# Transformer layer with convolution, S5, attention and routed top-2 experts

A Trainium2 kernel in Tile, and a series of changes to it. Each change is traced through the code, then its result is given.

The kernel runs one layer over 1024 tokens: mixer, attention, merge, a shared feed-forward part, routing, and 32 experts on blocks of 128 token slots. `route` leaves the token tables in `idx` and each block's expert and load flag and the number of blocks in `be`. `fetch(b)` works two blocks ahead: conditional DMAs on the sync queue bring weights into `wraw[b % 2]`, and a GpSimd gather brings token rows into `xg[b % 2]`. `block` splits weights and transposed tokens into high and low parts on ScalarE, VectorE and GpSimd, multiplies them on TensorE with `mm3`, and scatters the result into `yd`. Tile derives the waits from the code order of reads and writes, tags share a fixed number of slots or PSUM banks, and `tc.If` skips stretches past the block count.

## The inputs

The reference program's inputs, by name, type and shape:

~~~text
x: float32 [1, 1024, 1024]
c: float32 [1, 1024]
positions: int32 [1, 1024]
w_ada: float32 [1, 1024, 6144]
b_ada: float32 [1, 6144]
w_in: float32 [1, 1024, 5536]
conv_w: float32 [1, 3, 512]
ssm_a_re: float32 [1, 32, 64]
ssm_a_im: float32 [1, 32, 64]
ssm_b_re: float32 [1, 32, 64, 16]
ssm_b_im: float32 [1, 32, 64, 16]
ssm_c_re: float32 [1, 32, 16, 64]
ssm_c_im: float32 [1, 32, 16, 64]
ssm_d: float32 [1, 512]
ssm_log_dt: float32 [1, 32]
ssm_w_glu: float32 [1, 512, 1024]
q_norm: float32 [1, 256]
w_uq: float32 [1, 256, 768]
kv_norm: float32 [1, 128]
w_uk: float32 [1, 128, 512]
w_uv: float32 [1, 128, 512]
w_up_conv: float32 [1, 512, 1024]
w_up_ssm: float32 [1, 512, 1024]
w_up_attn: float32 [1, 512, 1024]
w_o: float32 [1, 1024, 1024]
ln_g: float32 [1, 2, 1024]
ln_b: float32 [1, 2, 1024]
router_w: float32 [1024, 32]
router_bias: float32 [32]
exp_w1: float32 [1, 32, 1024, 256]
exp_w3: float32 [1, 32, 1024, 256]
exp_w2: float32 [1, 32, 256, 1024]
shared_w1: float32 [1, 1024, 256]
shared_w3: float32 [1, 1024, 256]
shared_w2: float32 [1, 256, 1024]
~~~

## The kernel

This version passes the check below. Parts that the changes do not touch are left out, as marked.

~~~python
import math
from contextlib import ExitStack, nullcontext
import numpy as np
import concourse.bass as bass
import concourse.tile as tile
from concourse import mybir
from concourse.masks import make_identity
F32 = mybir.dt.float32
F32R = mybir.dt.float32r
BF = mybir.dt.bfloat16
I32 = mybir.dt.int32
AF = mybir.ActivationFunctionType
ALU = mybir.AluOpType
AX = mybir.AxisListType
PSUM = bass.MemoryType.PSUM
DRAM = bass.MemoryType.DRAM
D = 1024
S = 1024
NT = S // 128
KT = D // 128
H = 8
DK = 96
E = 32
BLK = 128
MAXB = 2 * S // BLK + E - 1
STRETCH = (0, 30, 32, 34, 38, MAXB)
ALPHA = 2.0 ** 0.25
LN_EPS = 1e-5
RMS_EPS = 1e-6
NEG = -1e30
MAGIC = 1.5 * 2.0 ** 23
def _parts(x, bits):
    out = []
    for _ in range(3):
        e = 2.0 ** (math.floor(math.log2(abs(x))) - bits + 1)
        out.append(math.floor(x / e) * e)
        x -= out[-1]
    return (*out, x)
PIO2 = _parts(math.pi / 2, 8)
INV_FREQ = np.float32(10000.0) ** (-np.arange(0, 32, 2, dtype=np.float32) / np.float32(32))
T_U, T_CQ, T_CKV, T_KR, T_CONV = 0, 4, 6, 7, 8
T_GC, T_GS, T_GA = 20, 28, 36
def bc(ap, axis, n):
    v = ap.unsqueeze(axis)
    shape = list(v.shape)
    shape[axis] = n
    return v.to_broadcast(shape)
class K:
    def __init__(self, tc, a, out, dbg=None, stop=None):
        self.tc, self.nc, self.a, self.out = tc, tc.nc, a, out
        self.dbg, self.stop = dbg or {}, stop
    def dump(self, name, ap):
        if name in self.dbg:
            self.nc.sync.dma_start(out=self.dbg[name], in_=ap)
    def ps(self, tag):
        return self.psum.tile([128, 512], F32, name="ps_" + tag, tag=tag, bufs=self.banks[tag])
    def banks_for(self, **banks):
        assert sum(banks.values()) <= 8
        if self.pst_ is not None:
            self.pst_.close()
        self.pst_ = self.ctx.enter_context(ExitStack())
        self.psum = self.pst_.enter_context(self.tc.tile_pool(name="psum", bufs=1, space=PSUM, reuse_waits="tile"))
        self.banks = banks
    def load(self, src, n=1024, pool=None):
        t = (pool or self.rawp).tile([128, 1024], F32, name="raw", tag="raw")
        self.nc.sync.dma_start(out=t[:, :n], in_=src)
        return t
    def split_into(self, hi, lo, src, hi_eng="act", lo_eng="dve"):
        nc = self.nc
        if hi_eng == "act":
            nc.scalar.copy(out=hi, in_=src)
        else:
            nc.vector.tensor_copy(out=hi, in_=src)
        e = nc.vector if lo_eng == "dve" else nc.gpsimd
        e.tensor_tensor(out=lo, in0=src, in1=hi.bitcast(F32), op=ALU.subtract)
    def split(self, src, n=1024, **kw):
        hi = self.whip.tile([128, 1024], F32R, name="whi", tag="whi")
        lo = self.whip.tile([128, 1024], F32R, name="wlo", tag="wlo")
        self.split_into(hi[:, :n], lo[:, :n], src[:, :n], **kw)
        return hi, lo
    def mm3(self, ps, wh, wl, xh, xl, first, last):
        mm = self.nc.tensor.matmul
        mm(ps, wl, xh, start=first, stop=False)
        mm(ps, wh, xl, start=False, stop=False)
        mm(ps, wh, xh, start=False, stop=last)
    def rsqrt(self, out, v, tmp, eps):
        nc = self.nc
        nc.vector.tensor_scalar(out=v, in0=v, scalar1=eps, scalar2=None, op0=ALU.add)
        nc.scalar.activation(out=out, in_=v, func=AF.Sqrt)
        nc.vector.reciprocal(out=out, in_=out)
        nc.vector.tensor_tensor(out=tmp, in0=out, in1=out, op=ALU.mult)
        nc.vector.tensor_tensor(out=tmp, in0=tmp, in1=v, op=ALU.mult)
        nc.vector.tensor_scalar(out=tmp, in0=tmp, scalar1=-0.5, scalar2=1.5, op0=ALU.mult, op1=ALU.add)
        nc.vector.tensor_tensor(out=out, in0=out, in1=tmp, op=ALU.mult)
    def proj(self, t, evac):
        raw = self.load(self.a["w_in"][t].rearrange("p k m -> p (k m)"))
        wh, wl = self.split(raw)
        for n in range(2):
            ps = self.ps("mm")
            for k in range(KT):
                self.mm3(ps, wh[:, k * 128:(k + 1) * 128], wl[:, k * 128:(k + 1) * 128],
                         self.hh[:, k, n * 512:(n + 1) * 512], self.hl[:, k, n * 512:(n + 1) * 512],
                         k == 0, k == KT - 1)
            evac(n, ps)
    def build(self):
        with ExitStack() as ctx:
            self.ctx = ctx
            tc = self.tc
            self.pst_ = None
            self.dram = ctx.enter_context(tc.tile_pool(name="dram", bufs=1, space=DRAM))
            self.cst = ctx.enter_context(tc.tile_pool(name="cst", bufs=1, reuse_waits="tile"))
            self.constants()
            dt = lambda n, shape: self.dram.tile(shape, F32, name=n)
            self.us, self.ys = dt("us", [512, S]), dt("ys", [512, S])
            self.cqd, self.krd = dt("cqd", [3, 128, S]), dt("krd", [64, S])
            self.sga, self.mgd = dt("sga", [KT, 128, S]), dt("mgd", [KT, 128, S])
            self.adad = dt("adad", [8, 512])
            self.x1d, self.h2d, self.yd = dt("x1d", [S, D]), dt("h2d", [S, D]), dt("yd", [2 * S, D])
            stream = ctx.enter_context(ExitStack())
            self.open_stream(stream, "right", 6, 2)
            if self.mixer() is False:
                return
            ost = ctx.enter_context(ExitStack())
            self.o = ost.enter_context(tc.tile_pool(name="opool", bufs=1, side="right", reuse_waits="tile")).tile([128, 4, S], F32, name="o")
            with tc.tile_pool(name="att", bufs=1, reuse_waits="tile") as self.att:
                self.banks_for(S=4, T=2, O=1, G=1)
                self.attention()
            if self.stop == "att":
                return
            wst = ctx.enter_context(ExitStack())
            mgp = wst.enter_context(tc.tile_pool(name="mgp", bufs=1, reuse_waits="tile"))
            self.mh = [mgp.tile([128, KT, 256], F32R, name=f"mh{c}") for c in range(4)]
            self.ml = [mgp.tile([128, KT, 256], F32R, name=f"ml{c}") for c in range(4)]
            with tc.tile_pool(name="mrp", bufs=1, reuse_waits="tile") as self.mrp:
                self.banks_for(up=6)
                self.merge()
            if self.stop == "merge":
                return
            ost.close()
            wop = wst.enter_context(tc.tile_pool(name="wop", bufs=1, reuse_waits="tile"))
            self.wo = []
            for k in range(KT):
                raw = self.load(self.a["w_o"][k])
                self.wo.append([wop.tile([128, D], F32R, name=f"wo{z}{k}") for z in "hl"])
                self.split_into(self.wo[k][0][:], self.wo[k][1][:], raw[:])
            stream.close()
            h2p = ctx.enter_context(tc.tile_pool(name="h2p", bufs=1, side="right", reuse_waits="tile"))
            self.h2 = [h2p.tile([128, D], F32, name=f"h2_{i}") for i in range(NT)]
            with tc.tile_pool(name="pst", bufs=1, reuse_waits="tile") as self.pst:
                self.banks_for(mm=6)
                self.post()
            wst.close()
            if self.stop == "post":
                return
            self.ffn(ctx)
    def open_stream(self, st, side, raws, parts):
        self.rawp = st.enter_context(self.tc.tile_pool(name="rawp", bufs=raws, side=side, reuse_waits="tile"))
        self.whip = st.enter_context(self.tc.tile_pool(name="whip", bufs=parts, side=side, reuse_waits="tile"))
    def constants(self):
        nc, cst = self.nc, self.cst
        self.ident = cst.tile([128, 128], F32, name="ident")
        make_identity(nc, self.ident[:])
        self.identb = cst.tile([128, 128], BF, name="identb")
        nc.vector.tensor_copy(out=self.identb[:], in_=self.ident[:])
        self.ones = cst.tile([128, 128], F32, name="ones")
        nc.vector.memset(self.ones[:], 1.0)
# ... lines 167 to 179 left out
    def mixer(self):
        tc, nc = self.tc, self.nc
        with ExitStack() as hs:
            hpool = hs.enter_context(tc.tile_pool(name="hpool", bufs=1, reuse_waits="tile"))
            self.hh = hpool.tile([128, KT, S], F32R, name="hh")
            self.hl = hpool.tile([128, KT, S], F32R, name="hl")
            with ExitStack() as st:
                self.adap = st.enter_context(tc.tile_pool(name="adap", bufs=1, reuse_waits="tile"))
# ... lines 188 to 191 left out
            with ExitStack() as st:
                self.qkv = st.enter_context(tc.tile_pool(name="qkv", bufs=1, reuse_waits="tile"))
                self.s5p = st.enter_context(tc.tile_pool(name="s5p", bufs=1, reuse_waits="tile"))
                with tc.tile_pool(name="s5t", bufs=1, reuse_waits="tile") as self.s5t:
# ... lines 196 to 203 left out
            with ExitStack() as st:
                self.brp = st.enter_context(tc.tile_pool(name="brp", bufs=1, reuse_waits="tile"))
# ... lines 206 to 209 left out
    def front(self):
        tc, nc, a = self.tc, self.nc, self.a
        cT = self.adap.tile([128, KT], F32, name="cT")
        nc.scalar.dma_start(out=cT[:], in_=a["c"])
        xs = []
        for i in range(NT):
            x = self.adap.tile([128, D], F32, name=f"x{i}")
            nc.scalar.dma_start(out=x[:], in_=a["x"][i * 128:(i + 1) * 128, :])
            xs.append(x)
        cs = self.adap.tile([128, KT], F32, name="cs")
        nc.scalar.activation(out=cs[:], in_=cT[:], func=AF.Sigmoid)
        nc.vector.tensor_tensor(out=cs[:], in0=cs[:], in1=cT[:], op=ALU.mult)
        condR = self.condR = self.cst.tile([128, KT, 32], F32, name="condR")
        nc.vector.tensor_copy(out=condR[:], in_=bc(cs[:], 2, 32))
        mv = self.adap.tile([128, NT, 2], F32, name="mv")
        for i in range(NT):
            bs = self.adap.tile([128, 2, 6], F32, name="bs", tag="bs", bufs=2)
# ... lines 227 to 229 left out
        rstd = self.adap.tile([128, NT], F32, name="rstd")
        tmp = self.adap.tile([128, NT], F32, name="rtmp")
        var = self.adap.tile([128, NT], F32, name="var")
# ... lines 233 to 237 left out
        row = self.adap.tile([128, 512], F32, name="adarow")
# ... lines 239 to 242 left out
        col = self.adap.tile([128, 16], F32, name="col")
# ... lines 244 to 247 left out
        for k in range(KT):
            for n in range(2):
# ... lines 250 to 253 left out
                ht = self.adap.tile([128, 512], F32, name="ht", tag="ht", bufs=3)
# ... lines 255 to 259 left out
    def exp_small(self, out, x, pool, shape, e):
        f = lambda n: pool.tile(shape, F32, name=n, tag="es_" + n)
        k, r, p = f("k"), f("r"), f("p")
        ki = pool.tile(shape, I32, name="ki", tag="es_ki")
# ... lines 264 to 279 left out
    def sincos(self, sin, cos, x, pool, shape, e):
        f = lambda n: pool.tile(shape, F32, name=n, tag="sc_" + n)
        g = lambda n: pool.tile(shape, I32, name=n, tag="sc_" + n)
# ... lines 283 to 321 left out
    def cmul(self, orr, oi, ar, ai, br, bi, tmp, e):
        e.tensor_tensor(out=orr, in0=ar, in1=br, op=ALU.mult)
        e.tensor_tensor(out=tmp, in0=ai, in1=bi, op=ALU.mult)
        e.tensor_tensor(out=orr, in0=orr, in1=tmp, op=ALU.subtract)
        e.tensor_tensor(out=oi, in0=ar, in1=bi, op=ALU.mult)
        e.tensor_tensor(out=tmp, in0=ai, in1=br, op=ALU.mult)
        e.tensor_tensor(out=oi, in0=oi, in1=tmp, op=ALU.add)
    def s5_params(self):
        nc, a, P = self.nc, self.a, self.s5p
        v = nc.vector
        f = lambda n, *s: P.tile([128, *s], F32, name=n)
        P2 = self.s5t
        t_ = lambda n, *s: P2.tile([128, *s], F32, name=n)
# ... lines 335 to 340 left out
        pos = P2.tile([128, 128], I32, name="pos")
# ... lines 342 to 357 left out
        self.ctab = self.qkv.tile([128, S], F32, name="ctab")
        nsn = t_("nsn", 128)
        v.tensor_scalar(out=nsn[:], in0=sn[:, 16:], scalar1=-1.0, scalar2=None, op0=ALU.mult)
        csd = self.csd = self.dram.tile([2, 32, S], F32, name="csd")
# ... lines 362 to 427 left out
    def proj_head(self):
        nc = self.nc
        for q in range(4):
            u = self.s5p.tile([128, 8, 128], F32, name="uq", tag="uq", bufs=2)
            def evac(n, ps, u=u):
                nc.scalar.copy(out=u[:, :, n * 64:(n + 1) * 64], in_=ps[:].rearrange("p (c j) -> p j c", j=8))
            self.proj(T_U + q, evac)
            nc.scalar.dma_start(out=self.us[q * 128:(q + 1) * 128, :], in_=u[:].rearrange("p j c -> p (j c)"))
        cq = self.qkv.tile([128, 3, S], F32, name="cq")
        for t in range(3):
            def evac(n, ps, t=t):
                nc.vector.tensor_copy(out=cq[:, t, n * 512:(n + 1) * 512], in_=ps[:])
            self.proj(T_CQ + t, evac)
        gain = self.qkv.tile([128, 3], F32, name="gain")
        nc.scalar.dma_start(out=gain[:], in_=self.a["qkv_norm"])
        half = lambda n: self.qkv.tile([128, 512], F32, name=n, tag=n)
# ... lines 444 to 458 left out
        def evac(n, ps):
            sl = slice(n * 512, (n + 1) * 512)
            t, k = half("nt1"), half("nt2")
            nc.vector.tensor_tensor(out=k[64:128, :], in0=ps[64:128, :], in1=self.ctab[64:128, sl], op=ALU.mult)
            nc.vector.tensor_tensor(out=t[64:128, :], in0=ps[0:64, :], in1=self.ctab[0:64, sl], op=ALU.mult)
            nc.vector.tensor_tensor(out=k[64:128, :], in0=k[64:128, :], in1=t[64:128, :], op=ALU.add)
            nc.scalar.dma_start(out=self.krd[:, sl], in_=k[64:128, :])
        self.proj(T_KR, evac)
    def s5_main(self):
        nc, P = self.nc, self.s5p
        v, gp = nc.vector, nc.gpsimd
        for q in range(4):
            f = lambda n, *s, bufs=1: P.tile([128, *s], F32, name=n, tag="q_" + n, bufs=bufs)
            pr = slice(4 * q, 4 * q + 4)
            X, G = f("X", 2, 4, 8, 16), f("G", 2, 4, 8, 16)
# ... lines 474 to 481 left out
            T = f("T", 2, 4, 128)
# ... lines 483 to 490 left out
            W = f("W", 2, 4, 128)
# ... lines 492 to 519 left out
            U = f("U", 8, 128, bufs=2)
# ... lines 521 to 561 left out
            Y = f("Y", 8, 128)
# ... lines 563 to 569 left out
    def up(self, src, m, hi, lo, evac):
        if m % 2 == 0:
            raw = self.load(src[m // 2].rearrange("p m k f -> p (m k f)"))
            self.upw = self.split(raw)
        wh, wl = (w[:, (m % 2) * 512:(m % 2 + 1) * 512] for w in self.upw)
        for n in range(2):
            ps = self.ps("up")
            sl = slice(n * 512, (n + 1) * 512)
            for k in range(4):
                ks = slice(k * 128, (k + 1) * 128)
                self.mm3(ps[:], wh[:, ks], wl[:, ks], hi[:, k, sl], lo[:, k, sl], k == 0, k == 3)
            evac(n, ps)
    def gate(self, t):
        sg = self.brp.tile([128, S], F32, name="sg", tag="sg", bufs=2)
        def evac(n, ps):
            self.nc.scalar.activation(out=sg[:, n * 512:(n + 1) * 512], in_=ps[:], func=AF.Sigmoid)
        self.proj(t, evac)
        return sg
    def branches(self):
# ... lines 589 to 593 left out
        for b in (1, 2):
            row = P.tile([128, 512], F32, name="row", tag="sg", bufs=2)
            self.ada_batch(b, row[:])
            nc.scalar.dma_start(out=self.adad[4 * b - 4:4 * b], in_=row[0:128:32, :])
        cw = P.tile([128, 4, 3], F32, name="cw")
        nc.scalar.dma_start(out=cw[:], in_=self.a["conv_w"])
        two = lambda: (P.tile([128, 4, S], F32R, name="ah", tag="ah"), P.tile([128, 4, S], F32R, name="al", tag="al"))
        ah, al = two()
        for t in range(4):
            gx = P.tile([128, S + 2], F32, name="gx", tag="sg", bufs=2)
            cv = P.tile([128, S], F32, name="cv", tag="cv", bufs=2)
            v.memset(gx[:, 0:2], 0.0)
            def evac_x(n, ps, gx=gx):
                nc.scalar.copy(out=gx[:, 2 + n * 512:2 + (n + 1) * 512], in_=ps[:])
            def evac_c(n, ps, gx=gx):
                sl = slice(2 + n * 512, 2 + (n + 1) * 512)
                v.tensor_tensor(out=gx[:, sl], in0=ps[:], in1=gx[:, sl], op=ALU.mult)
            def evac_b(n, ps, gx=gx, cv=cv, t=t):
                sl = slice(n * 512, (n + 1) * 512)
                w = lambda k: cw[:, t, k:k + 1]
                v.tensor_scalar(out=cv[:, sl], in0=gx[:, n * 512:n * 512 + 512], scalar1=w(0), scalar2=None, op0=ALU.mult)
                for k in (1, 2):
                    v.scalar_tensor_tensor(out=cv[:, sl], in0=gx[:, n * 512 + k:n * 512 + k + 512], scalar=w(k),
                                           in1=cv[:, sl], op0=ALU.mult, op1=ALU.add)
                v.tensor_tensor(out=cv[:, sl], in0=ps[:], in1=cv[:, sl], op=ALU.mult)
                self.split_into(ah[:, t, sl], al[:, t, sl], cv[:, sl])
# ... lines 620 to 622 left out
        mg = [P.tile([128, S], F32, name=f"mg{m}") for m in range(KT)]
        for m in range(KT):
            sg = self.gate(T_GC + m)
            def evac(n, ps, m=m, sg=sg):
                sl = slice(n * 512, (n + 1) * 512)
                v.tensor_tensor(out=mg[m][:, sl], in0=ps[:], in1=sg[:, sl], op=ALU.mult)
            self.up(self.a["w_up_conv"], m, ah, al, evac)
        gh, gl = two()
        for t in range(4):
            raw = self.load(self.ys[t * 128:(t + 1) * 128, :])
            g = P.tile([128, S], F32, name="cv", tag="cv", bufs=2)
# ... lines 634 to 636 left out
        z = P.tile([128, 4, S], F32, name="z")
# ... lines 638 to 640 left out
            def evac(n, ps, t=t, pv=pv):
                sl = slice(n * 512, (n + 1) * 512)
                nc.scalar.activation(out=z[:, t, sl], in_=ps[:], func=AF.Sigmoid)
                v.tensor_tensor(out=z[:, t, sl], in0=pv[n][:], in1=z[:, t, sl], op=ALU.mult)
# ... lines 645 to 650 left out
            def evac(n, ps, m=m, sg=sg):
                sl = slice(n * 512, (n + 1) * 512)
                v.tensor_tensor(out=sg[:, sl], in0=ps[:], in1=sg[:, sl], op=ALU.mult)
                nc.gpsimd.tensor_tensor(out=mg[m][:, sl], in0=mg[m][:, sl], in1=sg[:, sl], op=ALU.add)
            self.up(self.a["w_up_ssm"], m, zh, zl, evac)
            nc.scalar.dma_start(out=self.mgd[m], in_=mg[m][:])
    def attention(self):
        nc, P, a = self.nc, self.att, self.a
        v, act, pe = nc.vector, nc.scalar, nc.tensor
        f = lambda n, *s, dt=F32, **kw: P.tile([128, *s], dt, name=n, **kw)
# ... lines 661 to 688 left out
        krt = self.rawp.tile([128, S], F32, name="raw", tag="raw")
# ... lines 690 to 693 left out
        for h in range(H):
# ... lines 695 to 709 left out
            for c in range(4):
# ... lines 711 to 741 left out
                for kp in range(c + 1):
                    pt = self.ps("T")
                    for k2 in range(2):
                        ks = slice((2 * kp + k2) * 128, (2 * kp + k2 + 1) * 128)
                        for qi in range(2):
                            pe.transpose(pt[:, k2 * 256 + qi * 128:k2 * 256 + qi * 128 + 128], prob[qi][:, ks], self.ident[:])
                    ph = f("ph", 512, dt=F32R, tag="ph", bufs=3)
                    pl = f("pl", 512, dt=F32R, tag="pl", bufs=3)
                    self.split_into(ph[:], pl[:], pt[:])
                    for k2 in range(2):
                        kt = 2 * kp + k2
# ... lines 753 to 756 left out
    def merge(self):
        nc, P = self.nc, self.mrp
        v = nc.vector
        ah, al = P.tile([128, 4, S], F32R, name="oh"), P.tile([128, 4, S], F32R, name="ol")
        for t in range(4):
            self.split_into(ah[:, t], al[:, t], self.o[:, t])
        for m in range(KT):
            sg = P.tile([128, S], F32, name="sg2", tag="sg2", bufs=2)
            mg = P.tile([128, S], F32, name="mg2", tag="mg2", bufs=2)
            nc.scalar.dma_start(out=sg[:], in_=self.sga[m])
            nc.scalar.dma_start(out=mg[:], in_=self.mgd[m])
            def evac(n, ps, m=m, sg=sg, mg=mg):
                sl = slice(n * 512, (n + 1) * 512)
                v.tensor_tensor(out=sg[:, sl], in0=ps[:], in1=sg[:, sl], op=ALU.mult)
                nc.gpsimd.tensor_tensor(out=mg[:, sl], in0=mg[:, sl], in1=sg[:, sl], op=ALU.add)
                for c in range(2 * n, 2 * n + 2):
                    self.split_into(self.mh[c][:, m], self.ml[c][:, m], mg[:, c * 256:(c + 1) * 256])
            self.up(self.a["w_up_attn"], m, ah, al, evac)
        self.dump("mg2", self.mh[0][:].bitcast(F32))
    def row_bc(self, pool, name, src):
        t = pool.tile([128, D], F32, name=name)
        self.nc.scalar.dma_start(out=t[:], in_=src.partition_broadcast(128))
        return t
    def norm(self, out, x, pool):
        nc, v = self.nc, self.nc.vector
        bs = pool.tile([128, 2, 6], F32, name="nbs", tag="nbs", bufs=2)
        st = pool.tile([128, 8], F32, name="nst", tag="nst", bufs=2)
        for n in range(2):
            v.bn_stats(out=bs[:, n, :], in_=x[:, n * 512:(n + 1) * 512])
        v.bn_aggr(out=st[:, 0:2], in_=bs[:])
        self.rsqrt(st[:, 2:3], st[:, 1:2], st[:, 3:4], LN_EPS)
        v.tensor_scalar(out=out, in0=x, scalar1=st[:, 0:1], scalar2=st[:, 2:3], op0=ALU.subtract, op1=ALU.mult)
    def post(self):
        nc, P, a = self.nc, self.pst, self.a
        v, gp = nc.vector, nc.gpsimd
        ada = self.adad[:].rearrange("(z n) f -> z (n f)", n=2)
        g1, sh2, sc2 = (self.row_bc(P, n, ada[z:z + 1, :]) for n, z in (("g1", 0), ("sh2", 1), ("sc2", 2)))
        lg, lb = (self.row_bc(P, n, a[k][0:1, :]) for n, k in (("lg", "ln_g"), ("lb", "ln_b")))
        gp.tensor_scalar(out=sc2[:], in0=sc2[:], scalar1=1.0, scalar2=None, op0=ALU.add)
        for i in range(NT):
            x = P.tile([128, D], F32, name="xr", tag="xr", bufs=2)
            r = P.tile([128, D], F32, name="r", tag="r", bufs=2)
            nc.sync.dma_start(out=x[:], in_=a["x"][i * 128:(i + 1) * 128, :])
            c, ts = i // 2, slice((i % 2) * 128, (i % 2) * 128 + 128)
            for n in range(2):
# ... lines 802 to 810 left out
            gp.tensor_tensor(out=r[:], in0=r[:], in1=lb[:], op=ALU.add)
            nc.sync.dma_start(out=self.x1d[i * 128:(i + 1) * 128, :], in_=r[:])
            h2 = self.h2[i]
            self.norm(h2[:], r[:], P)
            v.tensor_tensor(out=h2[:], in0=h2[:], in1=sc2[:], op=ALU.mult)
            gp.tensor_tensor(out=h2[:], in0=h2[:], in1=sh2[:], op=ALU.add)
            nc.sync.dma_start(out=self.h2d[i * 128:(i + 1) * 128, :], in_=h2[:])
    def ffn(self, ctx):
        tc, nc, a = self.tc, self.nc, self.a
        v, gp, act, pe = nc.vector, nc.gpsimd, nc.scalar, nc.tensor
        rt = ctx.enter_context(tc.tile_pool(name="rt", bufs=1, reuse_waits="tile"))
        g2 = self.row_bc(rt, "g2", self.adad[:].rearrange("(z n) f -> z (n f)", n=2)[3:4, :])
        base = self.h2
        with ExitStack() as st:
            self.open_stream(st, "left", 4, 4)
            shp = st.enter_context(tc.tile_pool(name="shp", bufs=1, reuse_waits="tile"))
            self.banks_for(tr=2, lg=1, rt=1, mm=4)
            self.shared(rt, shp, base, g2)
        if self.stop == "shared":
            self.dump("wts", self.wts[:])
            self.dump("idx", self.idx[:])
            self.dump("be", self.be[:])
            for i in range(NT):
                self.dump(f"base{i}", base[i][:])
            return
        with ExitStack() as st:
            exq = st.enter_context(tc.tile_pool(name="exq", bufs=1, reuse_waits="tile"))
            self.banks_for(tr=2, th=1, h=2, y=3)
            self.experts(exq)
        self.open_stream(ctx, "left", 6, 1)
        with tc.tile_pool(name="fin", bufs=1, reuse_waits="tile") as fin:
            self.final(fin, base, g2)
    def shared(self, rt, P, base, g2):
        nc, a = self.nc, self.a
        v, gp, act, pe = nc.vector, nc.gpsimd, nc.scalar, nc.tensor
        rwh, rwl = (P.tile([128, KT, E], F32R, name=n) for n in ("rwh", "rwl"))
        raw = self.load(a["router_w"].rearrange("p k e -> p (k e)"), KT * E)
        fl = lambda t: t[:].rearrange("p k e -> p (k e)")
        self.split_into(fl(rwh), fl(rwl), raw[:, :KT * E])
        rbias = rt.tile([128, E], F32, name="rbias")
        act.dma_start(out=rbias[:], in_=a["router_bias"].partition_broadcast(128))
        th = P.tile([128, KT, S], F32R, name="th")
        tl = P.tile([128, KT, S], F32R, name="tl")
        s = rt.tile([128, NT, E], F32, name="s")
        for c in range(4):
            cs = slice(c * 256, (c + 1) * 256)
            for k in range(0, KT, 2):
                ps = self.ps("tr")
                for k2 in range(2):
                    for i in range(2):
                        pe.transpose(ps[:, k2 * 256 + i * 128:k2 * 256 + i * 128 + 128],
                                     self.h2[2 * c + i][:, (k + k2) * 128:(k + k2 + 1) * 128], self.ident[:])
                p3 = ps[:].rearrange("p (k t) -> p k t", k=2)
                self.split_into(th[:, k:k + 2, cs], tl[:, k:k + 2, cs], p3)
            ps = self.ps("lg")
            for k in range(KT):
                self.mm3(ps[0:E, 0:256], rwh[:, k], rwl[:, k], th[:, k, cs], tl[:, k, cs], k == 0, k == KT - 1)
            lt = P.tile([E, 256], F32, name="lt", tag="lt", bufs=2)
            v.tensor_copy(out=lt[:], in_=ps[0:E, 0:256])
# ... lines 870 to 874 left out
        hs = [P.tile([128, S], F32, name=f"hs{f}") for f in range(2)]
        for f in range(2):
            pa = []
            sgs = []
            for w in range(2):
                raw = self.load(a["sh13"][2 * f + w].rearrange("p k m -> p (k m)"))
                wh, wl = self.split(raw)
                for n in range(2):
                    sl = slice(n * 512, (n + 1) * 512)
                    ps = self.ps("mm")
                    for k in range(KT):
                        ks = slice(k * 128, (k + 1) * 128)
                        self.mm3(ps[:], wh[:, ks], wl[:, ks], th[:, k, sl], tl[:, k, sl], k == 0, k == KT - 1)
                    if w == 0:
                        act.activation(out=hs[f][:, sl], in_=ps[:], func=AF.Sigmoid)
                        v.tensor_tensor(out=hs[f][:, sl], in0=ps[:], in1=hs[f][:, sl], op=ALU.mult)
                    else:
                        v.tensor_tensor(out=hs[f][:, sl], in0=ps[:], in1=hs[f][:, sl], op=ALU.mult)
        hh = [self.split(hs[f]) for f in range(2)]
        w2 = [self.split(self.load(a["sh2w"][f])) for f in range(2)]
        for i in range(NT):
            x1 = self.load(self.x1d[i * 128:(i + 1) * 128, :])
# ... lines 897 to 905 left out
    def route(self, rt, P, s, rbias):
        nc = self.nc
        v, gp, pe = nc.vector, nc.gpsimd, nc.tensor
        f = lambda n, *sh, dt=F32, pool=P: pool.tile([128, *sh], dt, name=n)
        tt = lambda o, x, y, op: v.tensor_tensor(out=o, in0=x, in1=y, op=op)
        ts = lambda o, x, s1, s2, o0, o1=None: v.tensor_scalar(out=o, in0=x, scalar1=s1, scalar2=s2, op0=o0,
                                                              **({"op1": o1} if o1 is not None else {}))
        red = lambda o, x, op: v.tensor_reduce(out=o, in_=x, axis=AX.X, op=op)
        iot = f("iot", 128)
        gp.iota(iot[:], pattern=[[1, 128]], base=0, channel_multiplier=0, allow_small_or_imprecise_dtypes=True)
        pcol = f("pcol", 1)
        gp.iota(pcol[:], pattern=[[1, 1]], base=0, channel_multiplier=1, allow_small_or_imprecise_dtypes=True)
        hic = f("hic", 16)
        gp.iota(hic[:], pattern=[[1, 16]], base=0, channel_multiplier=0, allow_small_or_imprecise_dtypes=True)
        lt = f("ltri", 128, dt=BF)
        onesb = f("onesb", 128, dt=BF)
# ... lines 922 to 938 left out
        def first(oh, val, n, cand):
            red(mx[:], val, ALU.max)
            tt(cand, val, bc(mx[:], 2, n), ALU.is_equal)
            v.scalar_tensor_tensor(out=cand, in0=cand, scalar=-100.0, in1=bc(iot[:, :n], 1, NT), op0=ALU.mult, op1=ALU.add)
            red(mx[:], cand, ALU.min)
            ts(mx[:], mx[:], 100.0, None, ALU.add)
            tt(oh, bc(iot[:, :n], 1, NT), bc(mx[:], 2, n), ALU.is_equal)
# ... lines 946 to 953 left out
        first(oh[:, 1], sel[:], 32, cand[:])
        self.wts = f("wts", 2, NT, pool=rt)
        for k in range(2):
            tt(cand[:], oh[:, k], s[:], ALU.mult)
# ... lines 958 to 961 left out
        A = f("A", NT, 32, dt=BF)
# ... lines 963 to 968 left out
        for i in range(NT):
            pe.matmul(pr[:, i * 32:(i + 1) * 32], lt[:], A[:, i], start=True, stop=False)
            pe.matmul(pr[:, i * 32:(i + 1) * 32], onesb[:], Ac[:, i], start=False, stop=True)
        pe.matmul(pr[:, 256:288], onesb[:], Ac[:, NT], start=True, stop=True)
        nbi = f("nbi", 32, dt=I32)
        nb, be, bs = f("nb", 32), f("bend", 32), f("bst", 32)
        ts(nbi[:], pr[:, 256:288], float(BLK - 1), None, ALU.add)
        ts(nbi[:], nbi[:], 7, None, ALU.arith_shift_right)
        v.tensor_copy(out=nb[:], in_=nbi[:])
        one = f("one32", 32)
        v.memset(one[:], 1.0)
        v.tensor_tensor_scan(out=be[:], data0=one[:], data1=nb[:], initial=0.0, op0=ALU.mult, op1=ALU.add)
        tt(bs[:], be[:], nb[:], ALU.subtract)
        ts(bs[:], bs[:], float(BLK), None, ALU.mult)
        rk = f("rk", NT, 32)
        tt(rk[:], pr[:, 0:256].rearrange("p (i e) -> p i e", i=NT), bc(bs[:], 1, NT), ALU.add)
# ... lines 985 to 990 left out
        v.tensor_copy(out=di[:], in_=dst[:].rearrange("p k i -> p (k i)"))
        ts(dj[:], di[:], BLK - 1, None, ALU.bitwise_and)
        v.tensor_copy(out=rr[:], in_=dj[:])
        ts(dj[:], di[:], 7, None, ALU.arith_shift_right)
        v.tensor_copy(out=rb[:], in_=dj[:])
        hi_, hf = f("hfi", 1, dt=I32), f("hf", 2)
        ts(hi_[:], be[:, 31:32], 1.0, None, ALU.add)
        ts(hi_[:], hi_[:], 1, None, ALU.arith_shift_right)
        v.tensor_copy(out=hf[:, 0:1], in_=hi_[:])
# ... lines 1000 to 1002 left out
        R = f("R", 16, 128, dt=BF)
        B = f("B", 16, 3, MAXB, dt=BF)
        tt(R[:], bc(iot[:], 1, 16), bc(rr[:], 2, 128), ALU.is_equal)
        tt(B[:, :, 0], bc(iot[:, :MAXB], 1, 16), bc(rb[:], 2, MAXB), ALU.is_equal)
        tt(B[:, :, 1], B[:, :, 0], bc(hic[:], 2, MAXB), ALU.mult)
        ts(B[:, :, 2], B[:, :, 0], pcol[:], None, ALU.mult)
        pi = self.ps("rt")
        for j in range(16):
            pe.matmul(pi[:, :3 * MAXB], R[:, j], B[:, j].rearrange("p z b -> p (z b)"), start=j == 0, stop=j == 15)
        iv = f("iv", 3, MAXB)
        v.tensor_copy(out=iv[:], in_=pi[:, :3 * MAXB].rearrange("p (z b) -> p z b", z=3))
        self.idx = f("idx", 2, MAXB, dt=I32, pool=rt)
        pen, w = f("pen", MAXB), f("ivw", MAXB)
        ts(pen[:], iv[:, 0], -float(2 ** 20), float(2 ** 20), ALU.mult, ALU.add)
        tt(pen[:], pen[:], iv[:, 2], ALU.add)
# ... lines 1018 to 1021 left out
        v.tensor_copy(out=self.idx[:, 0], in_=w[:])
        self.be = f("be", 2 * MAXB + 1, dt=I32, pool=rt)
        cmp = f("cmp", MAXB, 32)
        pi_, odd, j = f("pi_", MAXB, dt=I32), f("odd", MAXB), f("pj", MAXB)
        v.tensor_copy(out=pi_[:], in_=iot[:, :MAXB])
        ts(pi_[:], pi_[:], 1, None, ALU.bitwise_and)
        v.tensor_copy(out=odd[:], in_=pi_[:])
        tt(j[:], iot[:, :MAXB], odd[:], ALU.subtract)
        ts(odd[:], odd[:], hf[:, 0:1], None, ALU.mult)
        v.scalar_tensor_tensor(out=j[:], in0=j[:], scalar=0.5, in1=odd[:], op0=ALU.mult, op1=ALU.add)
        tt(cmp[:], bc(be[:], 1, MAXB), bc(j[:], 2, 32), ALU.is_le)
        red(w[:], cmp[:], ALU.add)
        ts(w[:], w[:], float(E - 1), None, ALU.min)
        v.tensor_copy(out=self.be[:, :MAXB], in_=w[:])
        ld = f("ldf", MAXB)
        v.memset(ld[:], 1.0)
        tt(ld[:, 2:], w[:, 2:], w[:, :-2], ALU.not_equal)
        ts(j[:], iot[:, :MAXB], be[:, 31:32], None, ALU.is_lt)
        tt(ld[:], ld[:], j[:], ALU.mult)
        v.tensor_copy(out=self.be[:, MAXB:2 * MAXB], in_=ld[:])
        v.tensor_copy(out=self.be[:, 2 * MAXB:], in_=be[:, 31:32])
    def experts(self, P):
        tc, nc, a = self.tc, self.nc, self.a
        self.xg = [P.tile([128, D], F32, name=f"xg{i}") for i in range(2)]
        for x in self.xg:
            nc.gpsimd.memset(x[:], 0.0)
        self.wraw = [[P.tile([128, 2 * D], F32, name=f"wr{z}{q}") for q in range(3)] for z in range(2)]
        self.last_load = None
        nb = nc.values_load(self.be[0:1, 2 * MAXB:2 * MAXB + 1], min_val=0, max_val=MAXB)
        for b in range(2):
            self.fetch(b)
        for b0, b1 in zip(STRETCH, STRETCH[1:]):
            with tc.If(nb > b0) if b0 else nullcontext():
                self.last_load = None if b0 else self.last_load
                for b in range(b0, b1):
                    self.block(P, b)
    def fetch(self, b):
        nc = self.nc
        with ExitStack() as st:
            if self.last_load is not None:
                st.enter_context(self.tc.issue_after(self.last_load))
            e = nc.sync.value_load(self.be[0:1, b:b + 1], min_val=0, max_val=E - 1)
            ld = nc.sync.value_load(self.be[0:1, MAXB + b:MAXB + b + 1], min_val=0, max_val=1)
            for q in range(3):
                d = nc.sync.dma_start(out=self.wraw[b % 2][q][:], cond=ld,
                                      in_=self.a["exp"][bass.ds(e, 1), q].rearrange("z p n -> (z p) n"))
        self.last_load = d.ins
        nc.gpsimd.indirect_dma_start(out=self.xg[b % 2][:], out_offset=None, in_=self.h2d[:],
                                     in_offset=bass.IndirectOffsetOnAxis(ap=self.idx[:, 0, b:b + 1], axis=0),
                                     bounds_check=S - 1, oob_is_err=False)
    def block(self, P, b):
        nc, a = self.nc, self.a
        v, gp, act, pe = nc.vector, nc.gpsimd, nc.scalar, nc.tensor
        xg = self.xg[b % 2]
        w = []
        for q in range(6):
            tg, n = ("wa", 7) if q < 4 else ("wb", 3)
            w.append([P.tile([128, D], F32R, name=tg + z, tag=tg + z, bufs=n) for z in "hl"])
            self.split_into(w[q][0][:], w[q][1][:], self.wraw[b % 2][q // 2][:, (q % 2) * D:(q % 2 + 1) * D],
                            lo_eng="pool" if q % 3 == 2 else "dve")
        xh, xl = (P.tile([128, KT, 128], F32R, name=n, tag=n, bufs=2) for n in ("xh", "xl"))
        for n in range(2):
            ps = self.ps("tr")
            for k in range(4):
                pe.transpose(ps[:, k * 128:(k + 1) * 128], xg[:, (4 * n + k) * 128:(4 * n + k + 1) * 128], self.ident[:])
            fl = lambda t: t[:, 4 * n:4 * n + 4].rearrange("p k t -> p (k t)")
            self.split_into(fl(xh), fl(xl), ps[:])
        if b + 2 < MAXB:
            self.fetch(b + 2)
        ps = self.ps("h")
        for k in range(KT):
            wh, wl = w[k // 2]
            ks = slice((k % 2) * 512, (k % 2) * 512 + 512)
            self.mm3(ps[:], xh[:, k], xl[:, k], wh[:, ks], wl[:, ks], k == 0, k == KT - 1)
        hd = P.tile([128, 256], F32, name="hd", tag="hd", bufs=2)
        act.activation(out=hd[:], in_=ps[:, :256], func=AF.Sigmoid)
        v.tensor_tensor(out=hd[:], in0=ps[:, :256], in1=hd[:], op=ALU.mult)
        v.tensor_tensor(out=hd[:], in0=ps[:, 256:], in1=hd[:], op=ALU.mult)
        pt = self.ps("th")
        for k in range(2):
            pe.transpose(pt[:, k * 128:(k + 1) * 128], hd[:, k * 128:(k + 1) * 128], self.ident[:])
        hh, hl = (P.tile([128, 256], F32R, name=n, tag=n, bufs=2) for n in ("hh", "hl"))
        self.split_into(hh[:], hl[:], pt[:, :256])
        y = P.tile([128, D], F32, name="y", tag="y", bufs=2)
        for n in range(2):
            ps = self.ps("y")
            sl = slice(n * 512, (n + 1) * 512)
            for k in range(2):
                ks = slice(k * 128, (k + 1) * 128)
                self.mm3(ps[:], hh[:, ks], hl[:, ks], w[4 + k][0][:, sl], w[4 + k][1][:, sl], k == 0, k == 1)
            if n == 0:
                act.copy(out=y[:, sl], in_=ps[:])
            else:
                v.tensor_copy(out=y[:, sl], in_=ps[:])
        gp.indirect_dma_start(out=self.yd[:], in_=y[:], in_offset=None,
                              out_offset=bass.IndirectOffsetOnAxis(ap=self.idx[:, 1, b:b + 1], axis=0),
                              bounds_check=2 * S - 1, oob_is_err=False)
    def final(self, P, base, g2):
        nc, a = self.nc, self.a
        v, gp = nc.vector, nc.gpsimd
        lg, lb = (self.row_bc(P, n, a[k][1:2, :]) for n, k in (("lg2", "ln_g"), ("lb2", "ln_b")))
        for i in range(NT):
            ya = self.load(self.yd[i * 128:(i + 1) * 128, :])
            yb = self.load(self.yd[S + i * 128:S + (i + 1) * 128, :])
            r = P.tile([128, D], F32, name="fr", tag="fr", bufs=3)
# ... lines 1127 to 1132 left out
            gp.tensor_tensor(out=r[:], in0=r[:], in1=lb[:], op=ALU.add)
            nc.sync.dma_start(out=self.out[i * 128:(i + 1) * 128, :], in_=r[:])
def host(inputs):
    g = {k: np.asarray(v) for k, v in inputs.items()}
# ... lines 1137 to 1144 left out
    for t in range(4):
        cols.append(np.arange(1536 + 128 * t, 1664 + 128 * t))
    for t in range(3):
        cols.append(np.arange(2048 + 128 * t, 2176 + 128 * t))
    kr = np.arange(2432, 2464)
    sw = np.concatenate([kr[16:], kr[:16]])
    cols.append(np.concatenate([sw, sw, kr, kr]))
    for t in range(4):
        for b in range(3):
            cols.append(np.arange(512 * b + 128 * t, 512 * b + 128 * t + 128))
    for t in range(24):
        cols.append(np.arange(2464 + 128 * t, 2592 + 128 * t))
    w = w.reshape(KT, 128, -1)
    r["w_in"] = c(np.stack([w[:, :, j].transpose(1, 0, 2) for j in cols]))
# ... lines 1159 to 1191 left out
    ex = np.concatenate([w13, g["exp_w2"][0].reshape(E, 2, 128, D)], 1)
    r["exp"] = c(ex.reshape(E, 3, 2, 128, D).transpose(0, 1, 3, 2, 4).reshape(E, 3, 128, 2 * D))
    r["w_ukv"] = c(np.concatenate([g["w_uk"][0], g["w_uv"][0]], 1))
    return r
def kernel(**inputs):
    import concourse.bacc as bacc
    from concourse.bass_utils import run_bass_kernel_spmd
    arrays = host(inputs)
    nc = bacc.Bacc("TRN2", target_bir_lowering=False, num_devices=1)
    a = {k: nc.dram_tensor(k, v.shape, mybir.dt.from_np(v.dtype), kind="ExternalInput").ap() for k, v in arrays.items()}
    out = nc.dram_tensor("out", (S, D), F32, kind="ExternalOutput").ap()
    with tile.TileContext(nc, schedule_with_timeline_sim=True) as tc:
        K(tc, a, out).build()
    r = run_bass_kernel_spmd(nc, [arrays], core_ids=[0])
    return r.results[0]["out"].reshape(1, S, D)
~~~

## The check

Each version is built for the chip and then run in the instruction-level simulator with its race detector on. The run must end, and the outputs must be finite and agree with the reference within bounds. A version can fail by a data race (a PSUM bank conflict among them), a semaphore race, a deadlock, NaN or inf, wrong values, a read of memory that it has not written, or a refusal by the build. The simulator fills memory that was never written with NaN and refuses most reads of bytes that still belong to an earlier tile. Tile gives a tile its slot at its first write; tiles of one tag take their slots in the order in which the code first writes them, while other ready work may be reordered; a deadlock over slots is found when the kernel is built.

## Change 1, to the kernel above

~~~diff
--- before.py
+++ after.py
@@ -1,5 +1,5 @@
 import math
-from contextlib import ExitStack, nullcontext
+from contextlib import ExitStack
 import numpy as np
 import concourse.bass as bass
 import concourse.tile as tile
@@ -22,8 +22,7 @@
 DK = 96
 E = 32
 BLK = 128
-MAXB = 2 * S // BLK + E - 1
-STRETCH = (0, 30, 32, 34, 38, MAXB)
+MAXB = 2 * S // BLK + E
 ALPHA = 2.0 ** 0.25
 LN_EPS = 1e-5
 RMS_EPS = 1e-6
@@ -834,8 +833,9 @@
                 self.dump(f"base{i}", base[i][:])
             return
         with ExitStack() as st:
+            self.open_stream(st, "left", 1, 8)
             exq = st.enter_context(tc.tile_pool(name="exq", bufs=1, reuse_waits="tile"))
-            self.banks_for(tr=2, th=1, h=2, y=3)
+            self.banks_for(tr=3, h=2, y=3)
             self.experts(exq)
         self.open_stream(ctx, "left", 6, 1)
         with tc.tile_pool(name="fin", bufs=1, reuse_waits="tile") as fin:
@@ -1041,44 +1041,35 @@
         v.tensor_copy(out=self.be[:, MAXB:2 * MAXB], in_=ld[:])
         v.tensor_copy(out=self.be[:, 2 * MAXB:], in_=be[:, 31:32])
     def experts(self, P):
-        tc, nc, a = self.tc, self.nc, self.a
-        self.xg = [P.tile([128, D], F32, name=f"xg{i}") for i in range(2)]
+        nc, a = self.nc, self.a
+        self.xg = [P.tile([128, D], F32, name=f"xg{i}") for i in range(3)]
         for x in self.xg:
             nc.gpsimd.memset(x[:], 0.0)
         self.wraw = [[P.tile([128, 2 * D], F32, name=f"wr{z}{q}") for q in range(3)] for z in range(2)]
-        self.last_load = None
-        nb = nc.values_load(self.be[0:1, 2 * MAXB:2 * MAXB + 1], min_val=0, max_val=MAXB)
         for b in range(2):
             self.fetch(b)
-        for b0, b1 in zip(STRETCH, STRETCH[1:]):
-            with tc.If(nb > b0) if b0 else nullcontext():
-                self.last_load = None if b0 else self.last_load
-                for b in range(b0, b1):
-                    self.block(P, b)
+        for b in range(MAXB):
+            self.block(P, b)
     def fetch(self, b):
         nc = self.nc
-        with ExitStack() as st:
-            if self.last_load is not None:
-                st.enter_context(self.tc.issue_after(self.last_load))
-            e = nc.sync.value_load(self.be[0:1, b:b + 1], min_val=0, max_val=E - 1)
-            ld = nc.sync.value_load(self.be[0:1, MAXB + b:MAXB + b + 1], min_val=0, max_val=1)
-            for q in range(3):
-                d = nc.sync.dma_start(out=self.wraw[b % 2][q][:], cond=ld,
-                                      in_=self.a["exp"][bass.ds(e, 1), q].rearrange("z p n -> (z p) n"))
-        self.last_load = d.ins
-        nc.gpsimd.indirect_dma_start(out=self.xg[b % 2][:], out_offset=None, in_=self.h2d[:],
+        e = nc.sync.value_load(self.be[0:1, b:b + 1], min_val=0, max_val=E - 1)
+        ld = nc.sync.value_load(self.be[0:1, MAXB + b:MAXB + b + 1], min_val=0, max_val=1)
+        for q in range(3):
+            nc.sync.dma_start(out=self.wraw[b % 2][q][:], in_=self.a["exp"][bass.ds(e, 1), q].rearrange("z p n -> (z p) n"),
+                              cond=ld)
+        nc.gpsimd.indirect_dma_start(out=self.xg[b % 3][:], out_offset=None, in_=self.h2d[:],
                                      in_offset=bass.IndirectOffsetOnAxis(ap=self.idx[:, 0, b:b + 1], axis=0),
                                      bounds_check=S - 1, oob_is_err=False)
     def block(self, P, b):
         nc, a = self.nc, self.a
         v, gp, act, pe = nc.vector, nc.gpsimd, nc.scalar, nc.tensor
-        xg = self.xg[b % 2]
+        xg = self.xg[b % 3]
         w = []
         for q in range(6):
-            tg, n = ("wa", 7) if q < 4 else ("wb", 3)
-            w.append([P.tile([128, D], F32R, name=tg + z, tag=tg + z, bufs=n) for z in "hl"])
-            self.split_into(w[q][0][:], w[q][1][:], self.wraw[b % 2][q // 2][:, (q % 2) * D:(q % 2 + 1) * D],
-                            lo_eng="pool" if q % 3 == 2 else "dve")
+            w.append(self.split(self.wraw[b % 2][q // 2][:, (q % 2) * D:(q % 2 + 1) * D],
+                                lo_eng="pool" if q % 3 == 2 else "dve"))
+        if b + 2 < MAXB:
+            self.fetch(b + 2)
         xh, xl = (P.tile([128, KT, 128], F32R, name=n, tag=n, bufs=2) for n in ("xh", "xl"))
         for n in range(2):
             ps = self.ps("tr")
@@ -1086,8 +1077,6 @@
                 pe.transpose(ps[:, k * 128:(k + 1) * 128], xg[:, (4 * n + k) * 128:(4 * n + k + 1) * 128], self.ident[:])
             fl = lambda t: t[:, 4 * n:4 * n + 4].rearrange("p k t -> p (k t)")
             self.split_into(fl(xh), fl(xl), ps[:])
-        if b + 2 < MAXB:
-            self.fetch(b + 2)
         ps = self.ps("h")
         for k in range(KT):
             wh, wl = w[k // 2]
@@ -1097,7 +1086,7 @@
         act.activation(out=hd[:], in_=ps[:, :256], func=AF.Sigmoid)
         v.tensor_tensor(out=hd[:], in0=ps[:, :256], in1=hd[:], op=ALU.mult)
         v.tensor_tensor(out=hd[:], in0=ps[:, 256:], in1=hd[:], op=ALU.mult)
-        pt = self.ps("th")
+        pt = self.ps("tr")
         for k in range(2):
             pe.transpose(pt[:, k * 128:(k + 1) * 128], hd[:, k * 128:(k + 1) * 128], self.ident[:])
         hh, hl = (P.tile([128, 256], F32R, name=n, tag=n, bufs=2) for n in ("hh", "hl"))
@@ -1200,7 +1189,7 @@
     nc = bacc.Bacc("TRN2", target_bir_lowering=False, num_devices=1)
     a = {k: nc.dram_tensor(k, v.shape, mybir.dt.from_np(v.dtype), kind="ExternalInput").ap() for k, v in arrays.items()}
     out = nc.dram_tensor("out", (S, D), F32, kind="ExternalOutput").ap()
-    with tile.TileContext(nc, schedule_with_timeline_sim=True) as tc:
+    with tile.TileContext(nc) as tc:
         K(tc, a, out).build()
     r = run_bass_kernel_spmd(nc, [arrays], core_ids=[0])
     return r.results[0]["out"].reshape(1, S, D)
~~~

The change runs all `MAXB` blocks, now 48, without `tc.If` or `issue_after`, takes weight parts from `whip`, gives `xg` a third tile, and calls `fetch(b + 2)` before the transposes. Two things are to be checked: whether `xg[b % 3]` and `wraw[b % 2]` hold block `b`'s data until their last readers, and whether eight slots per tag in `whip` let every block's six splits get theirs.

Block `b` reads `wraw[b % 2]` only in its six `self.split(...)` calls, and `self.fetch(b + 2)` stands after them. Its DMAs write that same buffer, so they wait for those reads. With `ld` at 0 the old weights stay; `ALU.not_equal` and the `is_lt` product allow that only for an unchanged expert or a block past the count. The gather writes `xg[(b + 2) % 3]`, which block `b - 1` read last, while block `b` transposes `xg[b % 3]`. Both buffers hold.

Each block takes six `whi` and six `wlo`, and a tile takes any free slot of its tag. Splits 0 and 1 find one at the latest when everything up to splits 4 and 5 of block `b - 2` is freed, those two by its `y` matmuls; splits 2 to 5 at the latest when everything up to splits 0 to 3 of block `b - 1` is freed, those four by its `h` matmuls. Those need nothing later, so no circle forms.

`whip` takes 64 KiB per partition and `exq` 90, together 154, against 166 for the old `exq`. Banks are 3 + 2 + 3 = 8. Blocks past the count are no new case: the first stretch of the kernel above runs blocks 0 to 29 at any count, which can be as low as 2048 / 128 = 16.

Verdict: it passes the check.

Result: the version passed the check.

## Change 2, on top of change 1

~~~diff
--- before.py
+++ after.py
@@ -22,7 +22,8 @@
 DK = 96
 E = 32
 BLK = 128
-MAXB = 2 * S // BLK + E
+MAXB = 2 * S // BLK + E - 1
+STRETCH = (0, 30, 32, 34, 38, MAXB)
 ALPHA = 2.0 ** 0.25
 LN_EPS = 1e-5
 RMS_EPS = 1e-6
~~~

The change lowers `MAXB` from 48 to 47 and defines a tuple `STRETCH` ending in `MAXB`. Two things are to be checked: whether 47 blocks are enough for every routing of the 2048 token slots over 32 experts, and whether the shapes and slices of `be`, `idx` and `B`, and the guard on `fetch`, all agree with the new `MAXB`.

`ts(nbi[:], pr[:, 256:288], float(BLK - 1), None, ALU.add)` and the shift by 7 give an expert with n slots (n + 127) >> 7 blocks. Over 32 experts and 2048 slots the sum is at most (2048 + 32 × 127) / 128 = 47.75, hence 47. `j` is b/2 for an even block and (b - 1)/2 + `hf` for an odd one, with `hf` = (count + 1) >> 1. At a count of 47, `hf` is 24: even blocks 0 to 46 cover 0 to 23, odd blocks 1 to 45 cover 24 to 46. No routing needs a 48th block.

`be` has 2 × 47 + 1 = 95 columns: experts in 0 to 46, flags in 47 to 93, the count in 94. `fetch` reads columns `b` and `MAXB + b`, at most 46 and 93. `idx` and `B` end in `MAXB`, and `pi[:, :3 * MAXB]` is 141 of a bank's 512 columns. Two calls before the loop and one in each of blocks 0 to 44 fetch blocks 0 to 46 once each. The loop runs over `range(MAXB)`, so `STRETCH` steers nothing in `experts`.

Verdict: it passes the check.

Result: the version passed the check.

## Change 3, to the kernel above

~~~diff
--- before.py
+++ after.py
@@ -1,5 +1,5 @@
 import math
-from contextlib import ExitStack, nullcontext
+from contextlib import ExitStack
 import numpy as np
 import concourse.bass as bass
 import concourse.tile as tile
@@ -22,8 +22,7 @@
 DK = 96
 E = 32
 BLK = 128
-MAXB = 2 * S // BLK + E - 1
-STRETCH = (0, 30, 32, 34, 38, MAXB)
+MAXB = 2 * S // BLK + E
 ALPHA = 2.0 ** 0.25
 LN_EPS = 1e-5
 RMS_EPS = 1e-6
@@ -835,7 +834,7 @@
             return
         with ExitStack() as st:
             exq = st.enter_context(tc.tile_pool(name="exq", bufs=1, reuse_waits="tile"))
-            self.banks_for(tr=2, th=1, h=2, y=3)
+            self.banks_for(tr=3, h=2, y=3)
             self.experts(exq)
         self.open_stream(ctx, "left", 6, 1)
         with tc.tile_pool(name="fin", bufs=1, reuse_waits="tile") as fin:
@@ -1041,20 +1040,16 @@
         v.tensor_copy(out=self.be[:, MAXB:2 * MAXB], in_=ld[:])
         v.tensor_copy(out=self.be[:, 2 * MAXB:], in_=be[:, 31:32])
     def experts(self, P):
-        tc, nc, a = self.tc, self.nc, self.a
+        nc, a = self.nc, self.a
         self.xg = [P.tile([128, D], F32, name=f"xg{i}") for i in range(2)]
         for x in self.xg:
             nc.gpsimd.memset(x[:], 0.0)
         self.wraw = [[P.tile([128, 2 * D], F32, name=f"wr{z}{q}") for q in range(3)] for z in range(2)]
         self.last_load = None
-        nb = nc.values_load(self.be[0:1, 2 * MAXB:2 * MAXB + 1], min_val=0, max_val=MAXB)
         for b in range(2):
             self.fetch(b)
-        for b0, b1 in zip(STRETCH, STRETCH[1:]):
-            with tc.If(nb > b0) if b0 else nullcontext():
-                self.last_load = None if b0 else self.last_load
-                for b in range(b0, b1):
-                    self.block(P, b)
+        for b in range(MAXB):
+            self.block(P, b)
     def fetch(self, b):
         nc = self.nc
         with ExitStack() as st:
@@ -1079,6 +1074,8 @@
             w.append([P.tile([128, D], F32R, name=tg + z, tag=tg + z, bufs=n) for z in "hl"])
             self.split_into(w[q][0][:], w[q][1][:], self.wraw[b % 2][q // 2][:, (q % 2) * D:(q % 2 + 1) * D],
                             lo_eng="pool" if q % 3 == 2 else "dve")
+        if b + 2 < MAXB:
+            self.fetch(b + 2)
         xh, xl = (P.tile([128, KT, 128], F32R, name=n, tag=n, bufs=2) for n in ("xh", "xl"))
         for n in range(2):
             ps = self.ps("tr")
@@ -1097,7 +1094,7 @@
         act.activation(out=hd[:], in_=ps[:, :256], func=AF.Sigmoid)
         v.tensor_tensor(out=hd[:], in0=ps[:, :256], in1=hd[:], op=ALU.mult)
         v.tensor_tensor(out=hd[:], in0=ps[:, 256:], in1=hd[:], op=ALU.mult)
-        pt = self.ps("th")
+        pt = self.ps("tr")
         for k in range(2):
             pe.transpose(pt[:, k * 128:(k + 1) * 128], hd[:, k * 128:(k + 1) * 128], self.ident[:])
         hh, hl = (P.tile([128, 256], F32R, name=n, tag=n, bufs=2) for n in ("hh", "hl"))
@@ -1200,7 +1197,7 @@
     nc = bacc.Bacc("TRN2", target_bir_lowering=False, num_devices=1)
     a = {k: nc.dram_tensor(k, v.shape, mybir.dt.from_np(v.dtype), kind="ExternalInput").ap() for k, v in arrays.items()}
     out = nc.dram_tensor("out", (S, D), F32, kind="ExternalOutput").ap()
-    with tile.TileContext(nc, schedule_with_timeline_sim=True) as tc:
+    with tile.TileContext(nc) as tc:
         K(tc, a, out).build()
     r = run_bass_kernel_spmd(nc, [arrays], core_ids=[0])
     return r.results[0]["out"].reshape(1, S, D)
~~~

The change runs 48 blocks without `tc.If`, adds a `fetch(b + 2)` call before the `xg` transposes and keeps the one after them, and merges tag `th` into `tr`. Two things are to be checked: whether all six splits of block `b` read `wraw[b % 2]` before `fetch` rewrites it, and whether `xg[b % 2]` holds block `b`'s rows when the transposes read it.

The added call stands after the loop `for q in range(6):`, and the call after `self.split_into(fl(xh), fl(xl), ps[:])` stays in the code. The six splits of block `b` come before both calls, so the weight DMAs wait for them. The later call reads the same `be` columns and loads the same weights. `wraw[b % 2]` is read in time.

`self.xg` has two tiles, and (b + 2) % 2 equals b % 2. The added call's gather thus writes the very tile that `xg = self.xg[b % 2]` names, and the transposes of block `b` follow it in the code. As reads after a write they wait for it. In block 0, `fetch(0)` has put the rows of `idx[:, 0, 0:1]` into `xg[0]`; `fetch(2)` replaces them with the rows of `idx[:, 0, 2:3]`; only then do the transposes read.

Block 2's tokens go through block 0's expert and are scattered to block 0's places in `yd`. The 2048 slots fill at least 16 blocks, so this strikes at least 14. Every access is ordered and finite, but the output is wrong.

Verdict: it gives wrong values.

Result: the version gave wrong values.

~~~text
output 0 (1, 1024, 1024): relative error 6.212e-01 (under 2e-2 is asked for); farthest at (0, 232, 781): 52.144081115722656 for 464.8684997558594
~~~

## Change 4, to the kernel above

~~~diff
--- before.py
+++ after.py
@@ -1,5 +1,5 @@
 import math
-from contextlib import ExitStack, nullcontext
+from contextlib import ExitStack
 import numpy as np
 import concourse.bass as bass
 import concourse.tile as tile
@@ -22,8 +22,7 @@
 DK = 96
 E = 32
 BLK = 128
-MAXB = 2 * S // BLK + E - 1
-STRETCH = (0, 30, 32, 34, 38, MAXB)
+MAXB = 2 * S // BLK + E
 ALPHA = 2.0 ** 0.25
 LN_EPS = 1e-5
 RMS_EPS = 1e-6
@@ -835,7 +834,7 @@
             return
         with ExitStack() as st:
             exq = st.enter_context(tc.tile_pool(name="exq", bufs=1, reuse_waits="tile"))
-            self.banks_for(tr=2, th=1, h=2, y=3)
+            self.banks_for(tr=3, h=2, y=3)
             self.experts(exq)
         self.open_stream(ctx, "left", 6, 1)
         with tc.tile_pool(name="fin", bufs=1, reuse_waits="tile") as fin:
@@ -1041,20 +1040,16 @@
         v.tensor_copy(out=self.be[:, MAXB:2 * MAXB], in_=ld[:])
         v.tensor_copy(out=self.be[:, 2 * MAXB:], in_=be[:, 31:32])
     def experts(self, P):
-        tc, nc, a = self.tc, self.nc, self.a
+        nc, a = self.nc, self.a
         self.xg = [P.tile([128, D], F32, name=f"xg{i}") for i in range(2)]
         for x in self.xg:
             nc.gpsimd.memset(x[:], 0.0)
         self.wraw = [[P.tile([128, 2 * D], F32, name=f"wr{z}{q}") for q in range(3)] for z in range(2)]
         self.last_load = None
-        nb = nc.values_load(self.be[0:1, 2 * MAXB:2 * MAXB + 1], min_val=0, max_val=MAXB)
         for b in range(2):
             self.fetch(b)
-        for b0, b1 in zip(STRETCH, STRETCH[1:]):
-            with tc.If(nb > b0) if b0 else nullcontext():
-                self.last_load = None if b0 else self.last_load
-                for b in range(b0, b1):
-                    self.block(P, b)
+        for b in range(MAXB):
+            self.block(P, b)
     def fetch(self, b):
         nc = self.nc
         with ExitStack() as st:
@@ -1097,7 +1092,7 @@
         act.activation(out=hd[:], in_=ps[:, :256], func=AF.Sigmoid)
         v.tensor_tensor(out=hd[:], in0=ps[:, :256], in1=hd[:], op=ALU.mult)
         v.tensor_tensor(out=hd[:], in0=ps[:, 256:], in1=hd[:], op=ALU.mult)
-        pt = self.ps("th")
+        pt = self.ps("tr")
         for k in range(2):
             pe.transpose(pt[:, k * 128:(k + 1) * 128], hd[:, k * 128:(k + 1) * 128], self.ident[:])
         hh, hl = (P.tile([128, 256], F32R, name=n, tag=n, bufs=2) for n in ("hh", "hl"))
@@ -1200,7 +1195,7 @@
     nc = bacc.Bacc("TRN2", target_bir_lowering=False, num_devices=1)
     a = {k: nc.dram_tensor(k, v.shape, mybir.dt.from_np(v.dtype), kind="ExternalInput").ap() for k, v in arrays.items()}
     out = nc.dram_tensor("out", (S, D), F32, kind="ExternalOutput").ap()
-    with tile.TileContext(nc, schedule_with_timeline_sim=True) as tc:
+    with tile.TileContext(nc) as tc:
         K(tc, a, out).build()
     r = run_bass_kernel_spmd(nc, [arrays], core_ids=[0])
     return r.results[0]["out"].reshape(1, S, D)
~~~

The change runs 48 blocks in a plain loop without `tc.If`, merges tag `th` into `tr` with three banks, and drops `schedule_with_timeline_sim`. Two things are to be checked: whether blocks past the real count read only written bytes and leave `yd` unchanged, and whether the `issue_after(self.last_load)` edges, now unbroken over all blocks, form no cycle with the waits on `wraw`.

Columns 0 and 1 of `ld` stay 1 because the count is at least 2048 / 128 = 16, so both halves of `wraw` are loaded; both `xg` tiles are memset. For a block past the count, `is_lt` makes `ld` 0 and `wraw` keeps finite weights. No slot falls in such a block, so `iv[:, 0]` is 0 and `pen` is 2^20, beyond the bounds 1023 and 2047; `oob_is_err=False` drops such rows. The kernel above already depends on this, as its first stretch runs blocks 0 to 29 at any count. `yd` stays unchanged.

The edge places the sync instructions of `fetch(b + 2)` behind the last DMA of `fetch(b + 1)`. Their DMAs also wait for block `b`'s splits, which need `fetch(b)` and slots of `wa` and `wb`. Those slots are freed by `h` and `y` matmuls of earlier blocks, which need only earlier fetches. Every edge points back in the code, so no cycle exists. The gather, on GpSimd, waits for block `b`'s transposes.

Each block's three `tr` tiles are freed in code order by their splits.

Verdict: it passes the check.

Result: the version passed the check.
